# A change to a kernel

A Trainium2 kernel in Tile. Each change is traced through the code before it is run; then its result is given, and at the end why.

## The inputs

From the reference program:

~~~python
D_MODEL = 1024
BATCH = 1
SEQ = 256
DEPTH = 1
D_MIX = D_MODEL
N_MIXERS = 4
GROUP_W = D_MIX // N_MIXERS
CONF_KERNEL = 31
CONF_GROUPS = 4
GN_EPS = 1e-5
SCONV_KERNEL = 3
ATT_HEADS = 4
HEAD_DIM = GROUP_W // ATT_HEADS
MOBA_BLOCK = 256
MOBA_TOP_K = 3
Q_BLOCK = 128
LRU_BLOCKS = 4
LRU_BLOCK_W = GROUP_W // LRU_BLOCKS
LRU_CONV = 4
LRU_C = 8.0
D_FF = 4 * D_MODEL
RMS_EPS = 1e-6
CONF_COLS = 2 * GROUP_W
SC_COLS = 3 * GROUP_W
ATT_COLS = 3 * GROUP_W
LRU_COLS = 2 * GROUP_W
IN_COLS = CONF_COLS + SC_COLS + ATT_COLS + LRU_COLS
kernel_name = "hybrid_parallel_groups_moba_rglru_conv"
_drawn_inputs = setup_inputs
def setup_inputs(seed: int = 0) -> dict:
    key = jax.random.key(seed)
    ks = jax.random.split(key, 24)
    f32 = jnp.float32
    def nrm(k, shape, scale):
        return jax.random.normal(k, shape, f32) * scale
    def gain(k, shape):
        return 1.0 + 0.05 * jax.random.normal(k, shape, f32)
    u = jax.random.uniform(ks[20], (DEPTH, GROUP_W), f32, 0.9, 0.999)
    base = u ** (1.0 / LRU_C)
    lru_lam = jnp.log(base) - jnp.log1p(-base)
    return {
        "x": jax.random.normal(ks[0], (BATCH, SEQ, D_MODEL), f32),
        "pre_mix_g": gain(ks[1], (DEPTH, D_MODEL)),
        "w_in": nrm(ks[2], (DEPTH, D_MODEL, IN_COLS), D_MODEL ** -0.5),
        "conf_dw_w": nrm(ks[3], (DEPTH, CONF_KERNEL, GROUP_W), CONF_KERNEL ** -0.5),
        "conf_dw_b": nrm(ks[4], (DEPTH, GROUP_W), 0.02),
        "conf_gn_g": gain(ks[5], (DEPTH, GROUP_W)),
        "conf_gn_b": nrm(ks[6], (DEPTH, GROUP_W), 0.02),
        "sconv_w": nrm(ks[7], (DEPTH, SCONV_KERNEL, GROUP_W), SCONV_KERNEL ** -0.5),
        "lru_conv_w": nrm(ks[8], (DEPTH, LRU_CONV, GROUP_W), LRU_CONV ** -0.5),
        "lru_conv_b": nrm(ks[9], (DEPTH, GROUP_W), 0.02),
        "lru_wa": nrm(ks[10], (DEPTH, LRU_BLOCKS, LRU_BLOCK_W, LRU_BLOCK_W), LRU_BLOCK_W ** -0.5),
        "lru_ba": nrm(ks[11], (DEPTH, GROUP_W), 0.02),
        "lru_wx": nrm(ks[12], (DEPTH, LRU_BLOCKS, LRU_BLOCK_W, LRU_BLOCK_W), LRU_BLOCK_W ** -0.5),
        "lru_bx": nrm(ks[13], (DEPTH, GROUP_W), 0.02),
        "lru_lam": lru_lam,
        "w_out": nrm(ks[14], (DEPTH, D_MIX, D_MODEL), D_MIX ** -0.5),
        "post_mix_g": gain(ks[15], (DEPTH, D_MODEL)),
        "pre_mlp_g": gain(ks[16], (DEPTH, D_MODEL)),
        "mlp_w1": nrm(ks[17], (DEPTH, D_MODEL, D_FF), D_MODEL ** -0.5),
        "mlp_w2": nrm(ks[18], (DEPTH, D_FF, D_MODEL), D_FF ** -0.5),
        "post_mlp_g": gain(ks[19], (DEPTH, D_MODEL)),
    }
def setup_inputs(seed=0):
    import zlib
    import numpy as np
    out = dict(_drawn_inputs(seed))
    spreads = {}
    factors = {'conf_dw_b': 3.614, 'conf_gn_b': 7.267, 'lru_ba': 59.076, 'lru_bx': 35.296}
    for name, (base, spread) in spreads.items():
        noise = np.random.default_rng([zlib.crc32(name.encode()), seed]).standard_normal(out[name].shape)
        drawn = base * np.exp(spread * noise) if base else spread * noise
        out[name] = __import__('jax').numpy.asarray(drawn.astype(out[name].dtype))
    for name, factor in factors.items():
        out[name] = (out[name] * factor).astype(out[name].dtype)
    return out
~~~

## The kernel

This version passes the check below.

~~~python
from collections import deque
from contextlib import ExitStack
import concourse.bass as bass
import concourse.tile as tile
from concourse import mybir
from concourse.masks import make_identity
from concourse._compat import with_exitstack
F32 = mybir.dt.float32
F32R = mybir.dt.float32r
BF16 = mybir.dt.bfloat16
AF = mybir.ActivationFunctionType
ALU = mybir.AluOpType
AX = mybir.AxisListType
PSUM = bass.MemoryType.PSUM
P = 128
S = 256
D = 1024
KT = D // P
NW = 2048
WARM = 12
RMS_EPS = 1e-6
GN_EPS = 1e-5
CK, SK, LK = 31, 3, 4
HEADS = 4
HD = 64
SLOPES = [2.0 ** (-8.0 * (h + 1) / HEADS) for h in range(HEADS)]
C_CW, C_CB, C_GG, C_GB, C_SW = 0, 31, 32, 33, 34
C_LW, C_LB, C_BA, C_BX, C_LAM = 37, 41, 42, 43, 44
NPAR = 45
C_PRE = 2 * NPAR
C_MLP = C_PRE + KT
PCOLS = C_MLP + KT
HEAD = (("x0", "w0"), ("x1", "w1"), ("x2", "x3", "w2"), ("x4", "x5", "w3"), ("x6", "x7", "w4"), ("w5", "w6"), ("w7",))
HOFF = {b: PCOLS + i * S for i, b in enumerate(sum(HEAD, ()))}
HCOLS = PCOLS + 2 * KT * S
class InOrder:
    def __init__(self, tc, engine):
        self.tc, self.engine = tc, engine
    def __getattr__(self, name):
        f = getattr(self.engine, name)
        def issue(*args, **kwargs):
            ins = f(*args, **kwargs)
            return self.tc.keep_in_program_order(ins)
        return issue
@with_exitstack
def hybrid_layer(ctx, tc, x, head, win, wout, w1, w2, gates, rows, out):
    nc = tc.nc
    V, A, G, T, Q = (InOrder(tc, e) for e in (nc.vector, nc.scalar, nc.gpsimd, nc.tensor, nc.sync))
    cst = ctx.enter_context(tc.tile_pool(name="cst", bufs=1))
    wts = ctx.enter_context(tc.tile_pool(name="wts", bufs=4))
    big = ctx.enter_context(tc.tile_pool(name="big", bufs=1))
    few = ctx.enter_context(tc.tile_pool(name="few", bufs=2))
    wk_ctx = tc.tile_pool(name="wk", bufs=1)
    wk = wk_ctx.__enter__()
    pacc = ctx.enter_context(tc.tile_pool(name="pacc", bufs=1, space=PSUM))
    pmm = ctx.enter_context(tc.tile_pool(name="pmm", bufs=2, space=PSUM))
    psm = ctx.enter_context(tc.tile_pool(name="psm", bufs=2, space=PSUM))
    def sm(name):
        return psm.tile([P, 512], F32, tag="sm", name=name)
    def mm(name):
        return pmm.tile([P, 512], F32, tag="mm", name=name)
    seq = [("in", c) for c in (0, 1, 8, 5, 6, 7, 9, 3, 4, 2)]
    seq += [("out", c) for c in (3, 2, 1, 0)]
    seq += [("w1", 0)]
    for c in range(1, 16):
        seq += [("w1", c), ("w2", c - 1)]
    seq += [("w2", 15)]
    src = {"in": win, "out": wout, "w1": w1, "w2": w2}
    raw, hi, lo = {}, {}, {}
    def new_raw(n):
        k = seq[n]
        raw[k] = wts.tile([P, NW], F32, tag="raw", name=f"raw_{k[0]}{k[1]}")
        return raw[k], src[k[0]][k[1]]
    def load(n, parts=1):
        if n < len(seq):
            w, d = new_raw(n)
            for i in range(parts):
                c = slice(i * NW // parts, (i + 1) * NW // parts)
                Q.dma_start(w[:, c], d[:, c])
    def part(i, parts):
        return slice(i * NW // parts, (i + 1) * NW // parts)
    def split_hi(n, i=0, parts=1):
        if n < len(seq):
            k = seq[n]
            if i == 0:
                hi[k] = wts.tile([P, NW], F32R, tag="hi", name=f"hi_{k[0]}{k[1]}")
            c = part(i, parts)
            A.activation(hi[k][:, c], raw[k][:, c], AF.Copy)
    def split_lo(n, i=0, parts=1):
        if n < len(seq):
            k = seq[n]
            if i == 0:
                lo[k] = wts.tile([P, NW], F32R, tag="lo", name=f"lo_{k[0]}{k[1]}", bufs=3)
            c = part(i, parts)
            V.tensor_tensor(lo[k][:, c], raw[k][:, c], hi[k][:, c].bitcast(F32), op=ALU.subtract)
    def split(n, parts=1):
        for i in range(parts):
            split_hi(n, i, parts)
            split_lo(n, i, parts)
    prm = cst.tile([P, PCOLS], F32, name="prm")
    hd = big.tile([P, HCOLS], F32, tag="yy", name="hd")
    xs = [cst.tile([P, D], F32, name=f"x{t}") for t in range(2)]
    gw = wk.tile([P, 4, P], F32, name="gw")
    c = 0
    for blocks in HEAD:
        n = HOFF[blocks[-1]] + S
        Q.dma_start(hd[:, c:n], head[:, c:n])
        c = n
    def hb(b):
        return hd[:, HOFF[b]:HOFF[b] + S]
    def xpair(k):
        a, b = HOFF[f"x{k}"], HOFF[f"x{k + 1}"] - HOFF[f"x{k}"]
        return hd[:, a:a + 2 * b].rearrange("p (k c) -> p k c", c=b)[:, :, :S]
    load(1, 2)
    load(2, 2)
    load(3)
    warm = cst.tile([P, 256], BF16, name="warm")
    G.memset(warm, 0.0)
    pw = mm("warm")
    for _ in range(WARM):
        T.matmul(pw[:, :256], warm[:, :P], warm, start=True, stop=True)
    def pc(t, c, n=1):
        return prm[:, t * NPAR + c:t * NPAR + c + n]
    eps_r = cst.tile([P, 1], F32, name="eps_r")
    G.memset(eps_r, RMS_EPS)
    eps_g = cst.tile([P, 1], F32, name="eps_g")
    G.memset(eps_g, GN_EPS)
    ones = cst.tile([P, 1], F32, name="ones")
    G.memset(ones, 1.0)
    ident = cst.tile([P, P], F32, name="ident")
    G.memset(ident, 1.0)
    G.affine_select(out=ident, in_=ident, pattern=[[-1, P]], compare_op=ALU.is_equal, fill=0.0, base=0,
                    channel_multiplier=1)
    hF = wts.tile([P, KT, S], F32, tag="hi", name="hF")
    hT = big.tile([P, KT, S], F32R, tag="hT", name="hT")
    hL = big.tile([P, KT, S], F32R, tag="hL", name="hL")
    sq = [wk.tile([P, 2, 2, S], F32, name="sq", tag=t) for t in ("sqx", "pTs")]
    sq = [q[:, i] for q in sq for i in range(2)]
    def bank(b, name):
        return mm(name) if b < 0 else pacc.tile([P, 512], F32, tag=f"acc{b}", name=name)
    pu0 = [bank(b, f"pu0_{j}") for j, b in enumerate((-1, 0))]
    def native(k):
        for j in range(2):
            T.matmul(pu0[j][:, :S], hb(f"w{k}")[:, j * P:(j + 1) * P], hF[:, k, :], start=(k == 0), stop=(k == KT - 1))
    lam = hd[:, C_LAM:C_LAM + NPAR + 1:NPAR]
    spn = cst.tile([P, 2], F32, name="spn")
    spp = cst.tile([P, 2], F32, name="spp")
    nl = wk.tile([P, 2], F32, name="nl")
    ab = wk.tile([P, 2], F32, name="ab")
    e = wk.tile([P, 2], F32, name="e")
    sr = wk.tile([P, 2], F32, name="sr")
    s2 = wk.tile([P, 2], F32, name="s2")
    q = wk.tile([P, 2], F32, name="q_")
    A.preload_act_table(AF.Exp)
    def hf(k):
        V.tensor_scalar(hF[:, k, :], hb(f"x{k}"), hd[:, C_PRE + k:C_PRE + k + 1], None, op0=ALU.mult)
    def square(k):
        A.activation(sq[k // 2], xpair(k), AF.Square)
    def add(a, b):
        V.tensor_tensor(a, a, b, op=ALU.add)
    def h_hi(k):
        A.activation(hT[:, k:k + 2, :], hF[:, k:k + 2, :], AF.Copy)
    def h_lo(k):
        V.tensor_tensor(hL[:, k:k + 2, :], hF[:, k:k + 2, :], hT[:, k:k + 2, :].bitcast(F32), op=ALU.subtract)
    hf(0)
    hf(1)
    V.tensor_scalar(nl, lam, -1.0, None, op0=ALU.mult)
    square(0)
    h_hi(0)
    hf(2)
    V.tensor_tensor(ab, nl, lam, op=ALU.max)
    A.activation(e, ab, AF.Exp, scale=-1.0)
    G.tensor_copy(prm, hd[:, :PCOLS])
    hf(3)
    square(2)
    hf(4)
    add(sq[0], sq[1])
    square(4)
    h_hi(2)
    hf(5)
    add(sq[0], sq[2])
    square(6)
    A.preload_act_table(AF.Sqrt)
    hf(6)
    hf(7)
    add(sq[0], sq[3])
    V.tensor_scalar(sr, e, 2.0, None, op0=ALU.add)
    add(sq[0][:, 0], sq[0][:, 1])
    V.reciprocal(sr, sr)
    h_hi(4)
    h_hi(6)
    h_lo(0)
    h_lo(2)
    for k in range(5):
        native(k)
    R1 = cst.tile([P, S], F32, name="R1")
    R2 = cst.tile([P, S], F32, name="R2")
    rstd = cst.tile([P, 2], F32, name="rstd")
    pss = sm("pss")
    for t in range(2):
        T.matmul(pss[:, t:t + 1], sq[0][:, 0, t * P:(t + 1) * P], ones, start=True, stop=True)
    A.activation(rstd, pss[:, 0:2], AF.Sqrt, bias=eps_r, scale=1.0 / D)
    V.reciprocal(rstd, rstd)
    h_lo(4)
    native(5)
    pr = sm("pR")
    for t in range(2):
        T.transpose(pr[:, t * P:(t + 1) * P], rstd[:, t:t + 1].to_broadcast([P, P]), ident)
    native(6)
    native(7)
    G.tensor_tensor(sr, sr, e, op=ALU.mult)
    G.tensor_tensor(s2, sr, sr, op=ALU.mult)
    G.tensor_scalar(q, s2, 1.0 / 19, 1.0 / 17, op0=ALU.mult, op1=ALU.add)
    for n in (15, 13, 11, 9, 7, 5, 3, 1):
        G.tensor_tensor(q, q, s2, op=ALU.mult)
        G.tensor_scalar(q, q, 1.0 / n, None, op0=ALU.add)
    G.tensor_tensor(q, q, sr, op=ALU.mult)
    G.tensor_scalar(q, q, 2.0, None, op0=ALU.mult)
    G.tensor_scalar(nl, nl, 0.0, None, op0=ALU.max)
    G.tensor_tensor(q, q, nl, op=ALU.add)
    G.tensor_scalar(spn, q, -8.0, None, op0=ALU.mult)
    G.tensor_scalar(spp, q, 4.0, None, op0=ALU.mult)
    zpad = wk.tile([P, 2, CK - 1 + S], F32, name="zpad")
    G.memset(zpad[:, :, :CK - 1], 0.0)
    xpad = wk.tile([P, 2, LK - 1 + S], F32, name="xpad")
    G.memset(xpad[:, :, :LK - 1], 0.0)
    cpad = wk.tile([P, 2, SK - 1 + S], F32, name="cpad")
    G.memset(cpad[:, :, :SK - 1], 0.0)
    identb = cst.tile([P, P], BF16, name="identb")
    G.tensor_copy(identb, ident)
    bones = cst.tile([P, P], F32, name="bones")
    G.memset(bones, 0.0)
    G.memset(bones[0:64, 0:64], 1.0 / 64)
    G.memset(bones[64:128, 64:128], 1.0 / 64)
    bone2 = cst.tile([P, 2], F32, name="bone2")
    G.memset(bone2, 0.0)
    G.memset(bone2[0:64, 0:1], 1.0 / 64)
    G.memset(bone2[64:128, 1:2], 1.0 / 64)
    dist = wk.tile([P, S], F32, name="dist")
    G.iota(dist, pattern=[[1, S]], base=-P, channel_multiplier=-1, allow_small_or_imprecise_dtypes=True)
    G.affine_select(out=dist, in_=dist, pattern=[[-1, S]], compare_op=ALU.is_ge, fill=-1e30, base=P,
                    channel_multiplier=1)
    alibi = wk.tile([P, HEADS, S], BF16, name="alibi")
    vaug = wk.tile([P, 2, HEADS, HD + 1], F32, name="vaug")
    G.memset(vaug[:, :, :, HD:HD + 1], 1.0)
    yy = big.tile([P, 2, KT, S], F32R, tag="yy", name="yy")
    yT, yL = yy[:, 0], yy[:, 1]
    st = {}
    def f3(name, bufs=1, tag=None):
        return wk.tile([P, 2, S], F32, name=name, tag=tag or name, bufs=bufs)
    def y_hi_(k, yf):
        A.activation(yT[:, k:k + 2, :], yf, AF.Copy)
    def y_lo_(k, yf):
        V.tensor_tensor(yL[:, k:k + 2, :], yf, yT[:, k:k + 2, :].bitcast(F32), op=ALU.subtract)
    def two(pu):
        return pu.rearrange("p (j t) -> p j t", j=2)
    def proj(n, between=None):
        c = seq[n][1]
        pu = mm(f"pu{c}")
        H, L = hi["in", c], lo["in", c]
        for j in range(2):
            if j and between:
                between()
            o = pu[:, j * S:(j + 1) * S]
            for k in range(KT):
                ws = slice(j * 1024 + k * P, j * 1024 + (k + 1) * P)
                T.matmul(o, H[:, ws], hT[:, k, :], start=(k == 0), stop=False)
                T.matmul(o, H[:, ws], hL[:, k, :], start=False, stop=False)
                T.matmul(o, L[:, ws], hT[:, k, :], start=False, stop=(k == KT - 1))
        return two(pu)
    def proj_v(n):
        c = seq[n][1]
        pu = mm(f"pu{c}")
        H = hi["in", c].rearrange("p (j k n) -> p k j n", j=2, k=KT)
        L = lo["in", c].rearrange("p (j k n) -> p k j n", j=2, k=KT)
        for t in range(2):
            o = pu[:, t * S:(t + 1) * S]
            for k in range(KT):
                a, b = hT[:, k, t * P:(t + 1) * P], hL[:, k, t * P:(t + 1) * P]
                T.matmul(o, a, H[:, k], start=(k == 0), stop=False)
                T.matmul(o, a, L[:, k], start=False, stop=False)
                T.matmul(o, b, H[:, k], start=False, stop=(k == KT - 1))
        return two(pu)
    cacc = f3("cacc")
    taps = [deque((j, t) for j in range(1, CK)) for t in range(2)]
    def tap(j, t):
        V.scalar_tensor_tensor(cacc[:, t, :], zpad[:, t, j:j + S], pc(t, C_CW + j), cacc[:, t, :],
                               op0=ALU.mult, op1=ALU.add)
    def run_taps(n, t=None):
        c = t if t is not None else int(len(taps[1]) > len(taps[0]))
        for _ in range(n):
            c = c if taps[c] else 1 - c
            if taps[c]:
                tap(*taps[c].popleft())
            c = c if t is not None else 1 - c
    def conf_gate(t):
        g = st["cg", t] = wk.tile([P, S], F32, name="cg", tag="la")
        V.tensor_tensor(g, pu[t][0], R1, op=ALU.mult)
        s = st["sig", t] = wk.tile([P, S], F32, name="sig", tag="lt")
        A.activation(s, g, AF.Sigmoid)
    def conf_val(t):
        g = st["cg", t]
        V.tensor_tensor(g, pu[t][1], R1, op=ALU.mult)
        V.tensor_tensor(zpad[:, t, CK - 1:], g, st["sig", t], op=ALU.mult)
        A.activation(cacc[:, t, :], zpad[:, t, 0:S], AF.Identity, scale=pc(t, C_CW), bias=pc(t, C_CB))
    def gn_mean():
        pm = sm("pm")
        for t in range(2):
            T.matmul(pm[:, t * S:(t + 1) * S], bones, cacc[:, t, :], start=True, stop=True)
        zc = st["zc"] = f3("zc", tag="xc")
        V.tensor_tensor(zc, cacc, two(pm), op=ALU.subtract)
        st["zsq"] = f3("zsq", tag="rg")
        A.activation(st["zsq"], zc, AF.Square)
    def gn_var():
        pv = sm("pvar")
        for t in range(2):
            for i in range(2):
                c = (2 * t + i) * 2
                T.matmul(pv[:, c:c + 2], st["zsq"][:, t, i * P:(i + 1) * P], bone2, start=True, stop=True)
        rs = st["rs"] = wk.tile([P, 8], F32, name="rs")
        A.activation(rs, pv[:, 0:8], AF.Sqrt, bias=eps_g)
        V.reciprocal(rs, rs)
        rx = st["rx"] = f3("rx", tag="ig").rearrange("p j t -> p (j t)")
        A.activation(rx.rearrange("p (c n) -> p c n", n=64), rs.unsqueeze(2).to_broadcast([P, 8, 64]), AF.Copy)
        A.preload_act_table(AF.Silu)
    def gn_out():
        pr = sm("prs")
        for c in range(4):
            T.transpose(pr[:, c * P:(c + 1) * P], st["rx"][:, c * P:(c + 1) * P], ident)
        zc = st["zc"]
        y = st["cy"] = f3("yf", bufs=2)
        for t in range(2):
            V.tensor_tensor(zc[:, t, :], zc[:, t, :], pr[:, t * S:(t + 1) * S], op=ALU.mult)
            for o in (yT, y):
                A.activation(o[:, t, :], zc[:, t, :], AF.Silu, scale=pc(t, C_GG), bias=pc(t, C_GB))
        A.preload_act_table(AF.Sqrt)
    def gn_lo():
        y = st["cy"]
        for t in range(2):
            split_lo(13, t, 2)
            V.tensor_tensor(yL[:, t, :], y[:, t, :], yT[:, t, :].bitcast(F32), op=ALU.subtract)
    def scaled(o, pu, r=None):
        V.tensor_tensor(o, pu, (R1 if r is None else r)[:, None, :].to_broadcast([P, 2, S]), op=ALU.mult)
    def lru_conv(pu):
        scaled(xpad[:, :, LK - 1:], pu)
        xc = st["xc"] = f3("xc")
        for t in range(2):
            A.activation(xc[:, t, :], xpad[:, t, 0:S], AF.Identity, scale=pc(t, C_LW), bias=pc(t, C_LB))
    def lru_taps():
        xc = st["xc"]
        for j in range(1, LK):
            for t in range(2):
                V.scalar_tensor_tensor(xc[:, t, :], xpad[:, t, j:j + S], pc(t, C_LW + j), xc[:, t, :],
                                       op0=ALU.mult, op1=ALU.add)
    def lru_gates():
        xc = st["xc"]
        for w, nm, cb in ((0, "rg", C_BA), (1, "ig", C_BX)):
            pg = sm("pg")
            for t in range(2):
                T.matmul(pg[:, t * S:(t + 1) * S], gw[:, 2 * w + t, :], xc[:, t, :], start=True, stop=True)
            g = st[nm] = f3(nm)
            for t in range(2):
                A.activation(g[:, t, :], pg[:, t * S:(t + 1) * S], AF.Sigmoid, bias=pc(t, cb))
    def lru_exp():
        a, th = f3("la"), f3("lt")
        for t in range(2):
            A.activation(a[:, t, :], st["rg"][:, t, :], AF.Exp, scale=spn[:, t:t + 1])
            A.activation(th[:, t, :], st["rg"][:, t, :], AF.Tanh, scale=spp[:, t:t + 1])
        st["la"], st["lt"] = a, th
    def lru_scan():
        a, th, b = st["la"], st["lt"], st["ig"]
        V.scalar_tensor_tensor(th, a, 1.0, th, op0=ALU.add, op1=ALU.mult)
        run_taps(1)
        V.tensor_tensor(b, b, th, op=ALU.mult)
        run_taps(1)
        h = f3("lh", tag="rg")
        for t in range(2):
            V.tensor_tensor_scan(h[:, t, :], a[:, t, :], b[:, t, :], 0.0, op0=ALU.mult, op1=ALU.add)
        run_taps(1)
        st["ly"] = f3("yf", bufs=2)
        V.tensor_tensor(st["ly"], h, st["ge"], op=ALU.mult)
    def evac(name, pu, tag=None, r=None):
        st[name] = f3(name, tag=tag)
        scaled(st[name], pu, r)
    def att_v(pu):
        for t in range(2):
            A.activation(vaug[:, t, :, 0:HD], pu[:, t, :].rearrange("p (h d) -> p h d", h=HEADS), AF.Copy,
                         scale=rstd[:, t:t + 1])
    def att_scores():
        q, k = st["q"], st["k"]
        st["p"] = wk.tile([P, HEADS, 3 * P], F32, name="prob", tag="sqx")
        st["ps"] = []
        for i in range(2):
            n = (i + 1) * P
            ps = [sm("psc") if i == 0 else pacc.tile([P, 512], F32, tag=f"acc{o}", name="psc1") for o in range(2)]
            ps = [x_[:, :2 * n].rearrange("p (h s) -> p h s", s=n) for x_ in ps]
            for j in range(2):
                for o in range(2):
                    rows_ = slice(o * HD, (o + 1) * HD)
                    T.matmul(ps[o][:, j, :], q[rows_, j, i * P:(i + 1) * P], k[rows_, j, 0:n],
                             start=True, stop=False)
                for o in range(2):
                    T.matmul(ps[o][:, j, :], identb, alibi[:, 2 * j + o, S - n:S], start=False, stop=True)
            st["ps"].append(ps)
    def att_softmax():
        p = st["p"]
        mx = wk.tile([P, 8], F32, name="mx")
        mn = wk.tile([P, 8], F32, name="mn")
        for i in range(2):
            ps = st["ps"][i]
            for o in range(2):
                V.tensor_reduce(mx[:, 4 * i + 2 * o:4 * i + 2 * o + 2], ps[o], axis=AX.X, op=ALU.max)
            run_taps(1)
            V.tensor_scalar(mn[:, 4 * i:4 * i + 4], mx[:, 4 * i:4 * i + 4], -0.125, None, op0=ALU.mult)
            for o in range(2):
                for j in range(2):
                    c = 4 * i + 2 * o + j
                    A.activation(p[:, 2 * j + o, (P if i else 0):(3 * P if i else P)], ps[o][:, j, :], AF.Exp,
                                 scale=0.125, bias=mn[:, c:c + 1])
    def att_ptrans():
        p = st["p"]
        pT = st["pT"] = wk.tile([P, 3, HEADS, P], F32, name="pTs", tag="pTs")
        for b in range(3):
            pt = sm("ptp") if b < 2 else bank(2, "ptp2")
            for h in range(HEADS):
                T.transpose(pt[:, h * P:(h + 1) * P], p[:, h, b * P:(b + 1) * P], ident)
            A.activation(pT[:, b], pt.rearrange("p (h q) -> p h q", h=HEADS), AF.Copy)
    def att_pv():
        pT, v = st["pT"], vaug
        ao = st["ao"] = wk.tile([P, 2, HEADS, HD], F32, name="ao")
        rc = wk.tile([P, 2, HEADS, 1], F32, name="rc")
        for i in range(2):
            po = sm("po")[:, 0:HEADS * (HD + 1)].rearrange("p (h d) -> p h d", h=HEADS)
            for h in range(HEADS):
                for b in range(i + 1):
                    T.matmul(po[:, h, :], pT[:, i + b, h, :], v[:, b, h, :], start=(b == 0), stop=(b == i))
            V.reciprocal(rc[:, i], po[:, :, HD:HD + 1])
            for h in range(HEADS):
                A.activation(ao[:, i, h, :], po[:, h, 0:HD], AF.Copy, scale=rc[:, i, h, :])
    def att_out():
        pt = sm("pao")
        for t in range(2):
            for i in range(2):
                T.transpose(pt[:, t * S + i * P:t * S + (i + 1) * P], st["ao"][:, i, 2 * t:2 * t + 2, :], ident)
        y_hi_(4, two(pt))
        run_taps(4)
        y_lo_(4, two(pt))
    def sc_conv(pu):
        V.tensor_tensor(cpad[:, :, SK - 1:], pu, st["sc_c"], op=ALU.mult)
        acc = st["sacc"] = f3("sacc", tag="k")
        for t in range(2):
            A.activation(acc[:, t, :], cpad[:, t, 0:S], AF.Copy, scale=pc(t, C_SW))
        run_taps(3)
        split_lo(11)
        for j in range(1, SK):
            for t in range(2):
                V.scalar_tensor_tensor(acc[:, t, :], cpad[:, t, j:j + S], pc(t, C_SW + j), acc[:, t, :],
                                       op0=ALU.mult, op1=ALU.add)
    gr = []
    def grow(i):
        g = cst.tile([P, D], F32, name=f"grow{i}")
        Q.dma_start(g, rows[i:i + 1, :].to_broadcast([P, D]))
        gr.append(g)
    pu = {}
    load(4)
    split_hi(1, 0, 2)
    A.activation(R1, pr[:, :S], AF.Copy)
    split_lo(1, 0, 2)
    h_lo(6)
    split_hi(1, 1, 2)
    A.preload_act_table(AF.Sigmoid)
    A.activation(R2, R1, AF.Square)
    pu[0] = [p_[:, :S] for p_ in pu0]
    conf_gate(0)
    split_lo(1, 1, 2)
    pu[1] = proj(1)
    pu[1] = [pu[1][:, t] for t in range(2)]
    split_hi(2, 0, 2)
    conf_val(0)
    split_hi(2, 1, 2)
    split_lo(2, 0, 2)
    run_taps(2, 0)
    split_lo(2, 1, 2)
    split_hi(3)
    pu[2] = proj(2)
    conf_gate(1)
    run_taps(1, 0)
    split_lo(3)
    split_hi(4)
    conf_val(1)
    load(5)
    Q.dma_start(gw, gates)
    run_taps(2, 0)
    run_taps(1)
    for h in range(HEADS):
        G.tensor_scalar(alibi[:, h, :], dist, 8.0 * SLOPES[h], None, op0=ALU.mult)
    pu[3] = proj(3)
    load(6)
    lru_conv(pu[2])
    split_lo(4)
    split_hi(5)
    lru_taps()
    pu[4] = proj(4)
    evac("q", pu[3])
    load(7)
    split_lo(5)
    split_hi(6)
    run_taps(10)
    lru_gates()
    pu[5] = proj_v(5)
    evac("k", pu[4])
    split_lo(6)
    load(8)
    load(9)
    load(10)
    V.tensor_tensor(st["ig"], st["ig"], st["xc"], op=ALU.mult)
    run_taps(6)
    split_hi(7)
    att_scores()
    lru_exp()
    split_lo(7)
    run_taps(3)
    pu[6] = proj(6)
    load(11)
    att_v(pu[5])
    split_hi(8)
    split_hi(9)
    att_softmax()
    split_lo(8)
    pu[7] = proj(7)
    A.activation(st["lt"], st["lt"], AF.Sqrt)
    evac("ge", pu[6])
    A.activation(st["ge"], st["ge"], AF.Gelu_apprx_tanh)
    A.preload_act_table(AF.Sqrt)
    att_ptrans()
    run_taps(2)
    lru_scan()
    Q.dma_start(xs[0], x[0:P, :])
    Q.dma_start(xs[1], x[P:, :])
    pu[8] = proj(8)
    split_lo(9)
    evac("sc_c", pu[7], tag="q", r=R2)
    y_hi_(6, st["ly"])
    split_hi(10)
    grow(0)
    y_lo_(6, st["ly"])
    run_taps(1)
    split_lo(10)
    run_taps(6)
    split_hi(11)
    att_pv()
    pu[9] = proj(9)
    load(12)
    sc_conv(pu[8])
    load(13)
    load(14)
    att_out()
    run_taps(8)
    acc = [[pacc.tile([P, 512], F32, tag=f"acc{2 * t + h}", name=f"acc{t}{h}") for h in range(2)] for t in range(2)]
    def half(h):
        return slice(h * 512, (h + 1) * 512)
    def wide(name, c, a_hi, a_lo, t, o, cs, first, last):
        H, L = hi[name, c], lo[name, c]
        for k in range(2):
            a, b = a_hi(k, t), a_lo(k, t)
            w = slice(k * D + cs.start, k * D + cs.stop)
            T.matmul(o, a, H[:, w], start=first and k == 0, stop=False)
            T.matmul(o, a, L[:, w], start=False, stop=False)
            T.matmul(o, b, H[:, w], start=False, stop=last and k == 1)
    def mix(n, t, h):
        c = seq[n][1]
        wide("out", c, lambda k, t: yT[:, 2 * c + k, t * P:(t + 1) * P],
             lambda k, t: yL[:, 2 * c + k, t * P:(t + 1) * P], t, acc[t][h], half(h), n == 10, n == 13)
    def mix4(n):
        for t in range(2):
            for h in range(2):
                mix(n, t, h)
    mix4(10)
    y = f3("yf", bufs=2)
    split_hi(12)
    split_hi(13)
    split_hi(14)
    run_taps(2 * CK)
    scaled(st["sacc"], st["sacc"])
    mix(11, 0, 0)
    mix(11, 0, 1)
    gn_mean()
    V.tensor_tensor(y, pu[9], st["sacc"], op=ALU.mult)
    y_hi_(2, y)
    split_lo(12, 0, 2)
    y_lo_(2, y)
    mix(11, 1, 0)
    gn_var()
    split_lo(12, 1, 2)
    load(15)
    load(16)
    mix(11, 1, 1)
    gn_out()
    gn_lo()
    h2 = big.tile([P, KT, S], F32R, tag="hT", name="h2T")
    h2L = big.tile([P, KT, S], F32R, tag="hL", name="h2L")
    x1 = xs
    q2 = [cst.tile([P, 1], F32, name=f"q2_{t}") for t in range(2)]
    us = [wk.tile([P, D], F32, name=f"u{t}", tag=("sqx", "pTs")[t]) for t in range(2)]
    sss = [few.tile([P, 2], F32, name="ss2") for t in range(2)]
    def row_u(t, h, g, u):
        V.tensor_tensor(u[:, half(h)], acc[t][h], g[:, half(h)], op=ALU.mult)
    def row_sq(t, h, ss):
        scr = few.tile([P, D], BF16, name="scr", bufs=1)
        A.activation(scr[:, :512], acc[t][h], AF.Square, accum_out=ss[:, h:h + 1])
        if h == 0:
            V.tensor_scalar(ss[:, 0:1], ss[:, 0:1], 1.0 / D, RMS_EPS, op0=ALU.mult, op1=ALU.add)
    def row_rstd(ss):
        r = few.tile([P, 1], F32, name="r")
        A.activation(r, ss[:, 1:2], AF.Sqrt, bias=ss[:, 0:1], scale=1.0 / D)
        V.reciprocal(r, r)
        return r
    pth = {}
    def h2_trans(t, h):
        for b in range(4):
            if t and h and b:
                pth[h, b] = bank(b, "ptha")
            elif h == 0:
                pth[h, b] = (mm, sm)[b % 2]("pth")
            elif t:
                pth[h, b] = pth[0, b][:, P:]
            elif b == 0:
                pth[h, b] = bank(1, "pthb")
            else:
                pth[h, b] = pth[h, 0][:, b * P:]
            T.transpose(pth[h, b][:, :P], x1[t][:, (4 * h + b) * P:(4 * h + b + 1) * P], ident)
    def h2_hi(t, h):
        for b in range(4):
            k = 4 * h + b
            A.activation(h2[:, k, t * P:(t + 1) * P], pth[h, b][:, :P], AF.Copy, scale=prm[:, C_MLP + k:C_MLP + k + 1])
    def h2_lo(t, h):
        for b in range(4):
            k = 4 * h + b
            o, i = (slice(None), k, slice(t * P, (t + 1) * P)), pth[h, b][:, :P]
            g = prm[:, C_MLP + k:C_MLP + k + 1]
            V.scalar_tensor_tensor(h2L[o], i, g, h2[o].bitcast(F32), op0=ALU.mult, op1=ALU.subtract)
    def x1_out(t, h, r, parts=1):
        for i in range(parts):
            c = slice(h * 512 + i * 512 // parts, h * 512 + (i + 1) * 512 // parts)
            V.scalar_tensor_tensor(x1[t][:, c], us[t][:, c], r, x1[t][:, c], op0=ALU.mult, op1=ALU.add)
    pz = []
    def up0(t, k, which):
        H, L = hi["w1", 0], lo["w1", 0]
        ws = slice(k * S, (k + 1) * S)
        for i in which:
            T.matmul(pz[0][:, t * S:(t + 1) * S], (h2, h2, h2L)[i][:, k, t * P:(t + 1) * P], (H, L, H)[i][:, ws],
                     start=(k == 0 and i == 0), stop=(k == KT - 1 and i == 2))
    for n in (12, 13):
        for h in range(2):
            mix(n, 0, h)
    split_lo(14, 0, 4)
    split_lo(14, 1, 4)
    for h in range(2):
        row_sq(0, h, sss[0])
        row_u(0, h, gr[0], us[0])
        if h == 0:
            split_lo(14, 2, 4)
    r0 = row_rstd(sss[0])
    x1_out(0, 0, r0)
    x1_out(0, 1, r0)
    mix(12, 1, 0)
    mix(12, 1, 1)
    split_hi(15, 0, 2)
    split_hi(15, 1, 2)
    split_lo(15, 0, 2)
    h2_trans(0, 0)
    h2_trans(0, 1)
    mix(13, 1, 0)
    h2_hi(0, 0)
    h2_lo(0, 0)
    h2_hi(0, 1)
    h2_lo(0, 1)
    row_sq(1, 0, sss[1])
    row_u(1, 0, gr[0], us[1])
    split_lo(14, 3, 4)
    mix(13, 1, 1)
    pz.append(bank(0, "pz"))
    for k in range(6):
        up0(0, k, (0, 1, 2))
    row_sq(1, 1, sss[1])
    r1 = row_rstd(sss[1])
    x1_out(1, 0, r1, 2)
    h2_trans(1, 0)
    for k in range(6, KT):
        up0(0, k, (0, 1, 2))
    row_u(1, 1, gr[0], us[1])
    h2_hi(1, 0)
    x1_out(1, 1, r1, 2)
    h2_lo(1, 0)
    for k in range(KT // 2):
        up0(1, k, (0, 1))
    h2_trans(1, 1)
    h2_hi(1, 1)
    h2_lo(1, 1)
    split_lo(15, 1, 2)
    for k in range(KT // 2):
        up0(1, k, (2,))
    for k in range(KT // 2, KT):
        up0(1, k, (0, 1))
    for k in range(KT // 2, KT):
        up0(1, k, (2,))
    load(17)
    grow(1)
    wk_ctx.__exit__(None, None, None)
    wk = ctx.enter_context(tc.tile_pool(name="wk2", bufs=2))
    mh, ml = {}, {}
    def up(c, between=None):
        pu = mm(f"pm{c}")
        H, L = hi["w1", c], lo["w1", c]
        for j in range(2):
            if j and between:
                between()
            o = pu[:, j * S:(j + 1) * S]
            for k in range(KT):
                ws = slice(k * S + j * P, k * S + (j + 1) * P)
                T.matmul(o, H[:, ws], h2[:, k, :], start=(k == 0), stop=False)
                T.matmul(o, H[:, ws], h2L[:, k, :], start=False, stop=False)
                T.matmul(o, L[:, ws], h2[:, k, :], start=False, stop=(k == KT - 1))
        return pu
    def relu2(pu):
        m = wk.tile([P, 512], F32, name="mr")
        A.activation(m, pu, AF.Relu)
        V.tensor_tensor(m, m, m, op=ALU.mult)
        return m
    def act(c, m):
        mh[c] = wk.tile([P, 512], F32R, name="mh", bufs=3)
        ml[c] = wk.tile([P, 512], F32R, name="ml", bufs=3)
        A.activation(mh[c], m, AF.Copy)
        V.tensor_tensor(ml[c], m, mh[c].bitcast(F32), op=ALU.subtract)
    m0 = relu2(pz[0])
    def act0():
        pt = sm("ptm")
        for f in range(2):
            for t in range(2):
                T.transpose(pt[:, f * S + t * P:f * S + (t + 1) * P], m0[:, t * S + f * P:t * S + (f + 1) * P], ident)
        act(0, pt)
        accs[1, 2] = sm("acd")[:, :256]
    cols = {(t, h): half(h) for t in range(2) for h in range(2)}
    cols[1, 1], cols[1, 2] = slice(512, 768), slice(768, 1024)
    accs = {k: bank(2 * k[0] + k[1], "acd")[:, :v.stop - v.start] for k, v in cols.items() if k != (1, 2)}
    def down(c, t, h):
        wide("w2", c, lambda k, t: mh[c][:, k * S + t * P:k * S + (t + 1) * P],
             lambda k, t: ml[c][:, k * S + t * P:k * S + (t + 1) * P], t, accs[t, h], cols[t, h], c == 0, c == 15)
    for n in range(14, len(seq)):
        name, c = seq[n]
        if name == "w1":
            pm_ = up(c, act0 if c == 1 else None) if c else None
        elif c < 14:
            for t, h in sorted(cols):
                down(c, t, h)
        load(n + 4)
        split(n + 2)
        if pm_ is not None:
            act(c, relu2(pm_))
            pm_ = None
        if n == 14:
            for t in range(2):
                scr = few.tile([P, D], BF16, name="scr", bufs=1)
                ss = few.tile([P, 1], F32, name="ss")
                A.activation(scr, x1[t], AF.Square, accum_out=ss)
                V.tensor_scalar(q2[t], ss, 1.0 / D, RMS_EPS, op0=ALU.mult, op1=ALU.add)
                V.reciprocal(q2[t], q2[t])
    u = [wk.tile([P, D], F32, name="u") for t in range(2)]
    sss = [few.tile([P, 3], F32, name="ss2") for t in range(2)]
    def last_sq(t, h):
        A.activation(scrl[:, :cols[t, h].stop - cols[t, h].start], accs[t, h], AF.Square, scale=q2[t],
                     accum_out=sss[t][:, h:h + 1])
    def last_u(t, h):
        V.scalar_tensor_tensor(u[t][:, cols[t, h]], accs[t, h], q2[t], gr[1][:, cols[t, h]],
                               op0=ALU.mult, op1=ALU.mult)
    def finish(t, pieces):
        n = 1 + t
        r = few.tile([P, 1], F32, name="r")
        A.activation(r, sss[t][:, n:n + 1], AF.Sqrt, bias=sss[t][:, n - 1:n], scale=1.0 / D)
        V.reciprocal(r, r)
        for a, b in pieces:
            c = slice(a, b)
            V.scalar_tensor_tensor(u[t][:, c], u[t][:, c], r, x1[t][:, c], op0=ALU.mult, op1=ALU.add)
            Q.dma_start(out[t * P:(t + 1) * P, c], u[t][:, c])
    def last_sum(t, h):
        if h == 0:
            V.tensor_scalar(sss[t][:, 0:1], sss[t][:, 0:1], 1.0 / D, RMS_EPS, op0=ALU.mult, op1=ALU.add)
        else:
            V.scalar_tensor_tensor(sss[t][:, 1:2], sss[t][:, 1:2], 1.0 / D, sss[t][:, 0:1], op0=ALU.mult, op1=ALU.add)
    scrl = few.tile([P, D], BF16, name="scr", bufs=1)
    for n in (14, 15):
        for h in range(2):
            down(n, 0, h)
    for h in range(2):
        last_sq(0, h)
        if h == 0:
            last_sum(0, 0)
        last_u(0, h)
    finish(0, ((0, 512), (512, 1024)))
    for h in range(3):
        for n in (14, 15):
            down(n, 1, h)
        last_sq(1, h)
        if h < 2:
            last_sum(1, h)
        last_u(1, h)
    finish(1, ((0, 384), (384, 768), (768, 1024)))
def kernel(**inputs):
    import numpy as np
    import concourse.bacc as bacc
    from concourse.bass_utils import run_bass_kernel_spmd
    a = {k: np.asarray(v) for k, v in inputs.items()}
    con = np.ascontiguousarray
    arrays = {}
    arrays["x"] = con(a["x"][0])
    w = a["w_in"][0].reshape(KT, P, 20, P)
    wi = w.reshape(KT, P, 10, 2, P).transpose(2, 1, 3, 0, 4).reshape(10, P, NW).copy()
    wi[1] = w[:, :, (3, 1)].transpose(1, 2, 0, 3).reshape(P, NW)
    arrays["win"] = wi
    arrays["wout"] = con(a["w_out"][0].reshape(4, 2, P, D).transpose(0, 2, 1, 3).reshape(4, P, NW))
    arrays["w1"] = con(a["mlp_w1"][0].reshape(KT, P, 16, 256).transpose(2, 1, 0, 3).reshape(16, P, NW))
    arrays["w2"] = con(a["mlp_w2"][0].reshape(16, 2, P, D).transpose(0, 2, 1, 3).reshape(16, P, NW))
    per = np.concatenate([a["conf_dw_w"][0], a["conf_dw_b"], a["conf_gn_g"], a["conf_gn_b"], a["sconv_w"][0],
                          a["lru_conv_w"][0], a["lru_conv_b"], a["lru_ba"], a["lru_bx"], a["lru_lam"]], axis=0)
    per = per.T.reshape(2, P, NPAR)
    blocks = {f"x{k}": a["x"][0][:, k * P:(k + 1) * P].T for k in range(KT)}
    blocks |= {f"w{k}": w[k][:, (2, 0)].reshape(P, S) for k in range(KT)}
    arrays["head"] = con(np.concatenate([per[0], per[1], a["pre_mix_g"].reshape(KT, P).T,
                                         a["pre_mlp_g"].reshape(KT, P).T] + [blocks[b] for b in sum(HEAD, ())], axis=1))
    gates = np.zeros((P, 4, P), a["lru_wa"].dtype)
    for w, nm in enumerate(("lru_wa", "lru_wx")):
        for b in range(4):
            r = (b % 2) * 64
            gates[r:r + 64, 2 * w + b // 2, r:r + 64] = a[nm][0, b]
    arrays["gates"] = gates
    arrays["rows"] = con(np.concatenate([a["post_mix_g"], a["post_mlp_g"]], axis=0))
    names = ("x", "head", "win", "wout", "w1", "w2", "gates", "rows")
    arrays = {n: arrays[n] for n in names}
    nc = bacc.Bacc("TRN2", target_bir_lowering=False, num_devices=1)
    args = [nc.dram_tensor(f"in_{n}_dram", v.shape, mybir.dt.from_np(v.dtype), kind="ExternalInput").ap()
            for n, v in arrays.items()]
    out = nc.dram_tensor("out_0_dram", (S, D), F32, kind="ExternalOutput").ap()
    with tile.TileContext(nc) as tc:
        hybrid_layer(tc, *args, out)
    r = run_bass_kernel_spmd(nc, [{f"in_{n}_dram": v for n, v in arrays.items()}], core_ids=[0])
    return r.results[0]["out_0_dram"].reshape(1, S, D)
~~~

## The check

Each version is built for the chip and then run in the instruction-level simulator with its race detector on. The run must end, and the outputs must be finite and agree with the reference within bounds. A version can fail by a data race, a semaphore race, a deadlock, NaN or inf, wrong values, a read of memory that it has not written, or a refusal by the build. The simulator fills memory that was never written with NaN and refuses most reads of bytes that still belong to an earlier tile. Tile gives a tile its slot at its first write; tiles of one tag take their slots in the order in which the code first writes them, while other ready work may be reordered; a deadlock over slots is found when the kernel is built.

## Change 1, to the kernel above

~~~diff
--- before.py
+++ after.py
@@ -138,7 +138,7 @@
     sq = [q[:, i] for q in sq for i in range(2)]
     def bank(b, name):
         return mm(name) if b < 0 else pacc.tile([P, 512], F32, tag=f"acc{b}", name=name)
-    pu0 = [bank(b, f"pu0_{j}") for j, b in enumerate((-1, 0))]
+    pu0 = [bank(b, f"pu0_{j}") for j, b in enumerate((0, 1))]
     def native(k):
         for j in range(2):
             T.matmul(pu0[j][:, :S], hb(f"w{k}")[:, j * P:(j + 1) * P], hF[:, k, :], start=(k == 0), stop=(k == KT - 1))
@@ -191,7 +191,7 @@
     h_hi(6)
     h_lo(0)
     h_lo(2)
-    for k in range(5):
+    for k in range(7):
         native(k)
     R1 = cst.tile([P, S], F32, name="R1")
     R2 = cst.tile([P, S], F32, name="R2")
@@ -199,27 +199,12 @@
     pss = sm("pss")
     for t in range(2):
         T.matmul(pss[:, t:t + 1], sq[0][:, 0, t * P:(t + 1) * P], ones, start=True, stop=True)
-    A.activation(rstd, pss[:, 0:2], AF.Sqrt, bias=eps_r, scale=1.0 / D)
-    V.reciprocal(rstd, rstd)
-    h_lo(4)
-    native(5)
-    pr = sm("pR")
-    for t in range(2):
-        T.transpose(pr[:, t * P:(t + 1) * P], rstd[:, t:t + 1].to_broadcast([P, P]), ident)
-    native(6)
     native(7)
-    G.tensor_tensor(sr, sr, e, op=ALU.mult)
-    G.tensor_tensor(s2, sr, sr, op=ALU.mult)
-    G.tensor_scalar(q, s2, 1.0 / 19, 1.0 / 17, op0=ALU.mult, op1=ALU.add)
-    for n in (15, 13, 11, 9, 7, 5, 3, 1):
-        G.tensor_tensor(q, q, s2, op=ALU.mult)
-        G.tensor_scalar(q, q, 1.0 / n, None, op0=ALU.add)
-    G.tensor_tensor(q, q, sr, op=ALU.mult)
-    G.tensor_scalar(q, q, 2.0, None, op0=ALU.mult)
-    G.tensor_scalar(nl, nl, 0.0, None, op0=ALU.max)
-    G.tensor_tensor(q, q, nl, op=ALU.add)
-    G.tensor_scalar(spn, q, -8.0, None, op0=ALU.mult)
-    G.tensor_scalar(spp, q, 4.0, None, op0=ALU.mult)
+    def row_of_rstd():
+        pr = sm("pR")
+        for t in range(2):
+            T.transpose(pr[:, t * P:(t + 1) * P], rstd[:, t:t + 1].to_broadcast([P, P]), ident)
+        A.activation(R1, pr[:, :S], AF.Copy)
     zpad = wk.tile([P, 2, CK - 1 + S], F32, name="zpad")
     G.memset(zpad[:, :, :CK - 1], 0.0)
     xpad = wk.tile([P, 2, LK - 1 + S], F32, name="xpad")
@@ -243,6 +228,18 @@
     alibi = wk.tile([P, HEADS, S], BF16, name="alibi")
     vaug = wk.tile([P, 2, HEADS, HD + 1], F32, name="vaug")
     G.memset(vaug[:, :, :, HD:HD + 1], 1.0)
+    G.tensor_tensor(sr, sr, e, op=ALU.mult)
+    G.tensor_tensor(s2, sr, sr, op=ALU.mult)
+    G.tensor_scalar(q, s2, 1.0 / 19, 1.0 / 17, op0=ALU.mult, op1=ALU.add)
+    for n in (15, 13, 11, 9, 7, 5, 3, 1):
+        G.tensor_tensor(q, q, s2, op=ALU.mult)
+        G.tensor_scalar(q, q, 1.0 / n, None, op0=ALU.add)
+    G.tensor_tensor(q, q, sr, op=ALU.mult)
+    G.tensor_scalar(q, q, 2.0, None, op0=ALU.mult)
+    G.tensor_scalar(nl, nl, 0.0, None, op0=ALU.max)
+    G.tensor_tensor(q, q, nl, op=ALU.add)
+    G.tensor_scalar(spn, q, -8.0, None, op0=ALU.mult)
+    G.tensor_scalar(spp, q, 4.0, None, op0=ALU.mult)
     yy = big.tile([P, 2, KT, S], F32R, tag="yy", name="yy")
     yT, yL = yy[:, 0], yy[:, 1]
     st = {}
@@ -254,19 +251,18 @@
         V.tensor_tensor(yL[:, k:k + 2, :], yf, yT[:, k:k + 2, :].bitcast(F32), op=ALU.subtract)
     def two(pu):
         return pu.rearrange("p (j t) -> p j t", j=2)
+    def passes(o, H, L, x_hi, x_lo, ws, between=None):
+        for i, (w, h) in enumerate(((H, x_hi), (H, x_lo), (L, x_hi))):
+            for k in range(KT):
+                T.matmul(o, w[:, ws(k)], h[:, k, :], start=(i == 0 and k == 0), stop=(i == 2 and k == KT - 1))
+            if between and i == 0:
+                between()
     def proj(n, between=None):
         c = seq[n][1]
         pu = mm(f"pu{c}")
-        H, L = hi["in", c], lo["in", c]
         for j in range(2):
-            if j and between:
-                between()
-            o = pu[:, j * S:(j + 1) * S]
-            for k in range(KT):
-                ws = slice(j * 1024 + k * P, j * 1024 + (k + 1) * P)
-                T.matmul(o, H[:, ws], hT[:, k, :], start=(k == 0), stop=False)
-                T.matmul(o, H[:, ws], hL[:, k, :], start=False, stop=False)
-                T.matmul(o, L[:, ws], hT[:, k, :], start=False, stop=(k == KT - 1))
+            passes(pu[:, j * S:(j + 1) * S], hi["in", c], lo["in", c], hT, hL,
+                   lambda k: slice(j * 1024 + k * P, j * 1024 + (k + 1) * P), None if j else between)
         return two(pu)
     def proj_v(n):
         c = seq[n][1]
@@ -463,18 +459,21 @@
         gr.append(g)
     pu = {}
     load(4)
-    split_hi(1, 0, 2)
-    A.activation(R1, pr[:, :S], AF.Copy)
+    split_hi(1, 0, 4)
+    A.activation(rstd, pss[:, 0:2], AF.Sqrt, bias=eps_r, scale=1.0 / D)
+    V.reciprocal(rstd, rstd)
+    h_lo(4)
+    h_lo(6)
+    split_hi(1, 1, 4)
     split_lo(1, 0, 2)
-    h_lo(6)
+    pu[1] = proj(1, row_of_rstd)
+    pu[1] = [pu[1][:, t] for t in range(2)]
     split_hi(1, 1, 2)
     A.preload_act_table(AF.Sigmoid)
     A.activation(R2, R1, AF.Square)
     pu[0] = [p_[:, :S] for p_ in pu0]
     conf_gate(0)
     split_lo(1, 1, 2)
-    pu[1] = proj(1)
-    pu[1] = [pu[1][:, t] for t in range(2)]
     split_hi(2, 0, 2)
     conf_val(0)
     split_hi(2, 1, 2)
~~~

### Trace

1. The diff, in order.
   - `pu0` moves from (mm, acc0) to (acc0, acc1).
   - `native` runs k=0..6 early, then k=7 after the `pss` matmuls.
   - The rstd activation, reciprocal, `h_lo(4)` and the transposes leave that place. A function `row_of_rstd` now holds the `pR` transposes and the `R1` copy.
   - The GpSimd chain producing `spn` and `spp` moves after the `vaug` memset.
   - `passes` replaces the inner loop of `proj`: three sweeps of k, with `between` called after sweep 0 when j is 0.
   - The main sequence has `split_hi(1, 0, 4)`, rstd, `h_lo(4)`, `h_lo(6)`, `split_hi(1, 1, 4)`, `split_lo(1, 0, 2)`, then `proj(1, row_of_rstd)`. `split_hi(1, 1, 2)` and `split_lo(1, 1, 2)` stay behind it.

2. PSUM for `pu0`. The banks are pacc tags acc0 and acc1, one [128,512] fp32 tile each, which is 2 KiB. Could a later tile of the same tag wait for ever? The next users are the `psc1` tiles in `att_scores`. The last readers of `pu0` are `conf_gate(0)` (`pu[0][0]`) and `conf_val(0)` (`pu[0][1]`), both issued long before. pacc has no other tag change, so the slots free in order. On the mm tag, `warm` and `pu1` now come first with two slots, and nothing reads `warm` later. This closes.

3. The native accumulation. k=0 has start, k=7 has stop, and k=1..6 lie between. Each j has its own bank. `pss` sits in an sm bank, so its start flags clear bits elsewhere. The Trainium skill's PSUM page says the first-matmul flag clears the bits of the bank it writes, on the quadrants it touches. `hF` columns 0..7 are all written by `hf(0)`..`hf(7)` beforehand. This closes.

4. `row_of_rstd` inside the open group. Sweep 0 of j=0 leaves columns 0:256 of the `pu1` bank partly summed. The transposes then write `pR`, an sm tile. Two live tiles never share a bank, so the partial sum keeps its bits. The sm tag holds `pss` in one slot and `pR` in the other, and the `pss` reader (the Sqrt activation) is issued before `proj`. `rstd` is written by the activation and reciprocal before the transposes, and `ident` by GpSimd earlier. `R1` is written inside the function, before `A.activation(R2, R1, AF.Square)` and `conf_gate(0)`. This closes.

5. `hL` columns. `h_lo(0)` and `h_lo(2)` are early, and `h_lo(4)` and `h_lo(6)` precede `proj(1)`. Columns 0..7 are therefore covered, and `hT` is covered by the four `h_hi` calls. This closes.

6. GpSimd chain. `sr`, `e` and `nl` come from Vector and Scalar before it. `spn` and `spp` are first read in `lru_exp`, far later. The chain now lies after the `dist` and `vaug` work, with no reader between. `taps`, `cpad` and the other tiles do not depend on it. This closes.

7. Which weight columns of `hi["in", 1]` exist when `proj(1)` runs? `part(i, parts)` gives `i*2048/parts` to `(i+1)*2048/parts`.
   - `split_hi(1, 0, 4)` allocates the tile and writes 0:512.
   - `split_hi(1, 1, 4)` writes 512:1024.
   - `split_lo(1, 0, 2)` allocates `lo` and writes 0:1024, reading `hi` 0:1024, which is complete.
   - `split_hi(1, 1, 2)` would write 1024:2048, but it is issued after `proj`.
   - `split_lo(1, 1, 2)` would write `lo` 1024:2048, and it is later still.

8. Does `proj(1)` need those columns? The loop is `for j in range(2)` with `slice(j * 1024 + k * P, j * 1024 + (k + 1) * P)`.
   - j=0, k=0 reads 0:128, k=4 reads 512:640 and k=7 reads 896:1024. All are written.
   - j=1, sweep 0, k=0 reads `H[:, 1024:1152]`, k=4 reads 1536:1664 and k=7 reads 1920:2048. None has an earlier writer in the program.
   - j=1, sweep 2 reads `L[:, 1024:2048]`, equally without a writer.

9. Could the later write be ordered ahead of these reads? `proj` issues the matmuls in the code before `split_hi(1, 1, 2)`. Dependencies follow the traced order, so the later activation is a write after a read and must wait for the matmuls. `keep_in_program_order` also wraps every call. There is no edge by which the matmul would wait for the later activation. The call is immediate, since `pu[1] = proj(1, row_of_rstd)` runs both j trips before returning. Nothing defers j=1.

10. What do the bytes hold? The `hi` tag has four slots. `hF` takes the first, and `hi["in", 1]` is the second tile of that tag, so it takes a slot that nothing has used. No `hi["in", c]` tile precedes it, because `seq` index 0 is handled by `native`. wts is entered for the whole kernel, with no earlier pool giving up that space. The upper 4 KiB per partition of this tile is never-written memory, filled with NaN. The `lo` tile is the first of its own tag, in the same state. This suspicion holds on every schedule.

11. Remaining places. `zpad`, `conf_gate(0)` and `conf_val(0)` use `pu[0]` and `R1`, both ready. `proj` and `proj_v` for n from 2 on run after their full splits: `split_lo(2, 1, 2)` is before `proj(2)`. The fault is confined to n=1.

12. Weighing. The tag changes, the nested transposes and the moved chain all hold. The second half of `proj(1)` reads `hi` and `lo` columns 1024:2048 before any writer. The matmul at j=1, k=0 meets this first, before any NaN could reach an output. The forecast is a failure by a read of unwritten memory.

Verdict before the run: it reads memory that it has not written, or goes out of bounds (chance of passing: 3 in 100).

### Result

The version read memory that it had not written, or went out of bounds.

~~~text
RuntimeError: Attempt to read data for sbuf tensor hi_in1_243 (id: 47) accessed memory that's uninitialized
~~~

## Trying a fix

Step 8 found it: `hi_in1` is `hi["in", 1]`, whose columns 1024:2048 `proj(1, row_of_rstd)` reads at j=1 before `split_hi(1, 1, 2)`. `lo` has the same slip. Both second-half splits must precede the call, which runs both j trips.

~~~diff
--- before.py
+++ after.py
@@ -467,12 +467,12 @@
     split_hi(1, 1, 4)
     split_lo(1, 0, 2)
+    split_hi(1, 1, 2)
+    split_lo(1, 1, 2)
     pu[1] = proj(1, row_of_rstd)
     pu[1] = [pu[1][:, t] for t in range(2)]
-    split_hi(1, 1, 2)
     A.preload_act_table(AF.Sigmoid)
     A.activation(R2, R1, AF.Square)
     pu[0] = [p_[:, :S] for p_ in pu0]
     conf_gate(0)
-    split_lo(1, 1, 2)
     split_hi(2, 0, 2)
     conf_val(0)
~~~

Columns 0:2048 of `hi` and `lo` now have writers before any matmul of `proj(1)`. The splits need only `raw` from `load(1, 2)`, so program order on Scalar and Vector adds no cycle with the nested `R1` copy. No tile or slot is added. The remaining risk is a second fault among the moved banks, the three sweeps or the GpSimd chain; their slots and operands appear sound, so a pass is likely. Chance of passing: 92 in 100.

The patched version passed the check.

The pass confirms the reordering in the simulator; the patched version was not run on a chip. It cures the fault and keeps the nested `row_of_rstd`. It gives up running `conf_gate(0)` ahead of `split_lo(1, 1, 2)`, and the `R1` copy now follows `split_hi(1, 1, 2)`. "must precede the call" is too strong: calling both splits in `row_of_rstd` would also precede j=1. "need only `raw`" is false: `split_lo` also reads `hi`.

## Why change 1 failed

Every byte of an on-chip tile that a matmul reads needs a writer earlier in the code: Tile draws its dependencies in code order, so it does not hold a read back for a write that stands after it. The rule rests on the code order and on the check's refusal of unwritten memory. Before the change, `proj(1)` stood after `split_lo(1, 1, 2)`, which protected the second half.

A chip would be harmed too, by the code: it would multiply leftover bytes as weights (not run).

The trace in hindsight. The forecast before the change was run was right. Step 7, which laid out the columns written before the call, together with step 8, which ran j=1 past them, decided it. Step 9 correctly ruled out any help from the later activation. The result bears out step 10: the upper half had not been written. The patched version keeps the bank moves, the three sweeps, the nested `row_of_rstd` and the moved GpSimd chain, and its pass agrees with steps 2 to 6 for the simulator only. No second fault showed.

To carry over. When a call is moved ahead of part of the writes of a tile that it reads, list the columns already written and run every trip of the callee's loops against them, the last half included.
